# A change to a kernel

A Trainium2 kernel in Tile for eight cores. Each change is traced through the code before it is run; then its result is given, and at the end why.

## The inputs

From the reference program:

~~~python
D_MODEL = 1024
BATCH = 1
SEQ = 1024
DEPTH = 1
CTX_LEN = 256
GRID_W = 64
HEAD_DIM = 64
GQA_HEADS = 8
GQA_KV_HEADS = 2
GQA_GROUP = GQA_HEADS // GQA_KV_HEADS
DIFF_HEADS = 4
DIFF_V_DIM = 2 * HEAD_DIM
MIX_WIDTH = GQA_HEADS * HEAD_DIM + DIFF_HEADS * DIFF_V_DIM
A_Q_COLS = GQA_HEADS * HEAD_DIM
A_KV_COLS = GQA_KV_HEADS * HEAD_DIM
B_QK_COLS = DIFF_HEADS * 2 * HEAD_DIM
B_V_COLS = DIFF_HEADS * DIFF_V_DIM
QKV_COLS = A_Q_COLS + 2 * A_KV_COLS + 2 * B_QK_COLS + B_V_COLS
Q_BLOCK = 128
ROPE_THETA = 10000.0
N_EXPERTS = 32
TOP_K = 4
D_FF = D_MODEL
SWIGLU_ALPHA = 1.702
SWIGLU_LIMIT = 7.0
EXPERT_BLOCK = 128
N_MOD = 6
EPS = 1e-6
kernel_name = 'hybrid_gqa_diffattn_moe_dit_layer'
_drawn_inputs = setup_float32
def setup_float32(seed: int = 0) -> dict:
    key = jax.random.key(0)
    ks = jax.random.split(key, 21)
    f32 = jnp.float32
    nrm = lambda k, shape, s: jax.random.normal(k, shape, f32) * s
    return {
        'x': nrm(ks[0], (BATCH, SEQ, D_MODEL), 1.0),
        'c': nrm(ks[1], (BATCH, D_MODEL), 1.0),
        'ctx': nrm(ks[2], (BATCH, CTX_LEN, D_MODEL), 1.0),
        'c_ctx': nrm(ks[3], (D_MODEL,), 1.0),
        'w_ada': nrm(ks[4], (DEPTH, D_MODEL, N_MOD * D_MODEL), 0.5 * D_MODEL ** -0.5),
        'b_ada': nrm(ks[5], (DEPTH, N_MOD * D_MODEL), 0.02),
        'g_attn': 1.0 + nrm(ks[6], (DEPTH, D_MODEL), 0.05),
        'w_qkv': nrm(ks[7], (DEPTH, D_MODEL, QKV_COLS), D_MODEL ** -0.5),
        'gqa_q_norm': 1.0 + nrm(ks[8], (DEPTH, HEAD_DIM), 0.05),
        'gqa_k_norm': 1.0 + nrm(ks[9], (DEPTH, HEAD_DIM), 0.05),
        'diff_lambda': nrm(ks[10], (DEPTH, 4, HEAD_DIM), 0.1),
        'diff_subln': 1.0 + nrm(ks[11], (DEPTH, DIFF_V_DIM), 0.05),
        'w_o': nrm(ks[12], (DEPTH, MIX_WIDTH, D_MODEL), MIX_WIDTH ** -0.5),
        'g_ffn': 1.0 + nrm(ks[13], (DEPTH, D_MODEL), 0.05),
        'w_router': nrm(ks[14], (DEPTH, D_MODEL, N_EXPERTS), D_MODEL ** -0.5),
        'b_router': nrm(ks[15], (DEPTH, N_EXPERTS), 0.01),
        'w_in': nrm(ks[16], (DEPTH, N_EXPERTS, D_MODEL, 2 * D_FF), D_MODEL ** -0.5),
        'b_in': nrm(ks[17], (DEPTH, N_EXPERTS, 2 * D_FF), 0.02),
        'w_out': nrm(ks[18], (DEPTH, N_EXPERTS, D_FF, D_MODEL), D_FF ** -0.5),
        'b_out': nrm(ks[19], (DEPTH, N_EXPERTS, D_MODEL), 0.02),
        'g_final': 1.0 + nrm(ks[20], (D_MODEL,), 0.05),
    }
def setup_float32(seed=0):
    import zlib
    import numpy as np
    out = dict(_drawn_inputs(seed))
    spreads = {}
    factors = {'g_attn': 5.981,
     'gqa_q_norm': 8.0,
     'gqa_k_norm': 8.0,
     'diff_lambda': 3.655,
     'diff_subln': 3.831,
     'b_router': 21.079,
     'b_in': 23.407,
     'b_out': 29.661,
     'g_ffn': 3.292}
    for name, (base, spread) in spreads.items():
        noise = np.random.default_rng([zlib.crc32(name.encode()), seed]).standard_normal(out[name].shape)
        drawn = base * np.exp(spread * noise) if base else spread * noise
        out[name] = __import__('jax').numpy.asarray(drawn.astype(out[name].dtype))
    for name, factor in factors.items():
        out[name] = (out[name] * factor).astype(out[name].dtype)
    return out
def setup_inputs():
    return {k: jnp.asarray(v).astype(jnp.bfloat16) for k, v in setup_float32(0).items()}
~~~

## The kernel

This version passes the check below. Parts that the changes do not touch are left out, as marked.

~~~python
import math
import numpy as np
import concourse.bass as bass
from concourse import mybir
from concourse.engine_type import EngineType
F32 = mybir.dt.float32
BF = mybir.dt.bfloat16
FR = mybir.dt.float32r
F16 = mybir.dt.float16
U32 = mybir.dt.uint32
I32 = mybir.dt.int32
ALU = mybir.AluOpType
AF = mybir.ActivationFunctionType
AX = mybir.AxisListType
GROUPS = [list(range(8))]
EPS = 1e-6
TL = 64
CAP = 128 + TL
def input_shard_spec():
    ex = ("core_a", "core_b", "hbm")
    return {
        "w_in": (None, ex, None, None),
        "b_in": (None, ex, None),
        "w_out": (None, ex, None, None),
    }
def _tables():
    rows = 1024 // 64
    row = np.repeat(np.arange(rows, dtype=np.float32), 64)
    col = np.tile(np.arange(64, dtype=np.float32), rows)
    inv = 10000.0 ** (-np.arange(16, dtype=np.float32) / 16)
    ang = np.stack([row[:, None] * inv, col[:, None] * inv], axis=1).astype(np.float32)
    cos, sin = np.cos(ang), np.sin(ang)
    c = np.stack([cos, cos], axis=2).reshape(1024, 64)
    s = np.stack([-sin, sin], axis=2).reshape(1024, 64)
    f = lambda a: a.reshape(8, 128, 64).transpose(1, 0, 2).reshape(128, 512)
    return np.concatenate([f(c), f(s)], axis=1).astype(np.float32)
def _consts():
    p = np.arange(128, dtype=np.float32)[:, None]
    j = np.tile(np.arange(8, dtype=np.float32)[None, :], (128, 1))
    one = np.ones_like(p)
    h, t = p // 64, p % 64
    return np.concatenate(
        [
            np.eye(128, dtype=np.float32),
            np.tile(np.arange(1, CAP + 1, dtype=np.float32)[None, :], (128, 1)),
            np.triu(np.ones((128, 128), dtype=np.float32)),
            p + 1,
            128 * j,
            512 * h + t + 64 * j,
            1024 + p,
            2 * (1152 + p % TL),
            one,
            2 * one,
            0 * one,
            (p >= TL) * 1.0,
            CAP * (j[:, 0:6]),
        ],
        axis=1,
    ).astype(np.float32)
def kernel(tc, ins, outs):
    nc = tc.nc
    V, A, P, T, S = nc.vector, nc.scalar, nc.gpsimd, nc.tensor, nc.sync
    out = outs[0]
    x_in, ctx_in = ins["x"][0], ins["ctx"][0]
    w_ada, b_ada, w_qkv = ins["w_ada"][0], ins["b_ada"][0], ins["w_qkv"][0]
    w_in, w_out = ins["w_in"][0], ins["w_out"][0]
    b_in, b_out = ins["b_in"][0], ins["b_out"][0]
    tab = nc.inline_tensor(_tables(), name="rope_tab")
    cst_d = nc.inline_tensor(_consts(), name="const_tab")
    NCST = 128 + CAP + 128 + 17 + 6 + 6
    modrow_d = nc.dram_tensor("modrow", [32, 128], F32)
    h2_d = nc.dram_tensor("h2all", [1024, 1024], BF)
    y_d = nc.dram_tensor("ypart", [1280, 1024], BF)
    with tc.sbuf_pool(name="arena", bufs=1) as ar, tc.sbuf_pool(name="sm", bufs=1) as sm, tc.sbuf_pool(
        name="wk", bufs=2
    ) as wk:
        def at(name, shape, dt, off):
            return ar.tile(shape, dt, name=name, tag=name, offset=off)
        x_sb = at("x_sb", [128, 10, 1024], BF, 0)
        xT = at("xT", [128, 8, 1280], FR, 20480)
        wx = at("wx", [128, 8, 448], FR, 61440)
        wcx = at("wcx", [128, 8, 384], FR, 75776)
        wq = at("wq", [128, 8, 448], BF, 88064)
        rows = at("rows", [128, 10, 448], F32, 95232)
        TC = at("TC", [128, 8, 2, 64], F32, 113152)
        TS = at("TS", [128, 8, 2, 64], F32, 117248)
        wa1 = at("wa1", [128, 8, 256], BF, 127488)
        wa2 = at("wa2", [128, 8, 512], BF, 131584)
        qk = at("qk", [128, 10, 4, 64], FR, 143872)
        qT = [at(f"qT{c}", [128, 1024], FR, 154272 + 4096 * c) for c in range(2)]
        kT = [at(f"kT{c}", [128, 1280], FR, 162464 + 5120 * c) for c in range(2)]
        vec = sm.tile([18, 128], BF, name="vec")
        vec2 = sm.tile([76, 128], BF, name="vec2")
        gq = sm.tile([128, 2, 64], BF, name="gq")
        idf = sm.tile([128, 128], F32, name="idf")
        xo = sm.tile([128, 1024], BF, name="xo")
        tabs = at("tabs", [128, 2, 8, 64], F32, 139776)
        cst = sm.tile([128, NCST - 128], F32, name="cst")
        dl = sm.tile([128, 4, 64], BF, name="dl")
        subg = sm.tile([128, 128], BF, name="subg")
        brt = sm.tile([128, 32], BF, name="brt")
        wrt = sm.tile([128, 8, 32], BF, name="wrt")
        idb = sm.tile([128, 128], BF, name="idb")
        idr = sm.tile([128, 128], FR, name="idr")
        idh = sm.tile([128, 128], F16, name="idh")
        trih = sm.tile([128, 128], F16, name="trih")
        onesh = sm.tile([128, 128], F16, name="onesh")
        half = sm.tile([128, 32], F32, name="half")
        zt = at("zt", [128, 1024], BF, 121344)
        warm = sm.tile([128, 1], F32, name="warm")
        iota1 = cst[:, 0:CAP]
        C0 = CAP + 128
        pcol, jcol, rcol = cst[:, C0 : C0 + 1], cst[:, C0 + 1 : C0 + 9], cst[:, C0 + 9 : C0 + 17]
        spare, mulc, hadd = cst[:, C0 + 17 : C0 + 19], cst[:, C0 + 19 : C0 + 21], cst[:, C0 + 21 : C0 + 23]
        capr = cst[:, C0 + 23 : C0 + 29]
        vcol = sm.tile([128, 76], F32, name="vcol")
        vc = sm.tile([128, 18], F32, name="vc")
        va = sm.tile([128, 10, 65], F16, name="va")
        vb = sm.tile([128, 10, 129], F16, name="vb")
        lam = sm.tile([128, 1], F32, name="lam")
        ss = sm.tile([128, 10], F32, name="ss")
        rs = sm.tile([128, 10], F32, name="rs")
        mods = sm.tile([128, 8, 5], F32, name="mods")
        m2r = sm.tile([4, 128], F32, name="m2r")
        av = sm.tile([128, 2, 8], F32, name="av")
        shh = sm.tile([128, 2, 8], F16, name="shh")
        bx = at("bx", [128, 448], F32, 123392)
        bc = at("bc", [128, 384], F32, 125184)
        s2 = sm.tile([128, 10, 2], F32, name="s2")
        r2 = sm.tile([128, 10, 2], F32, name="r2")
        mxp = sm.tile([128, 2, 8, 3], F32, name="mxp")
        mxb = sm.tile([128, 16 + 128], BF, name="mxb")
        m1x = sm.tile([128, 5], F32, name="m1x")
        def rsqrt(dst, src, n, scale):
            tmp = wk.tile([128, n], F32, name="rsq", tag=f"rsq{n}")
            V.tensor_scalar(tmp[:], src, scale, EPS, op0=ALU.mult, op1=ALU.add)
            return P.tensor_tensor(dst, tmp[:], half[:, 0:n], ALU.pow)
        pid = S.partition_id()
        kv = pid // 4
        dh = pid // 2
        wo = at("wo", [128, 8, 1024], F16, 20480)
        wor = at("wor", [128, 8, 1024], BF, 123392)
        sh2r = at("sh2r", [8, 128], F32, 61440)
        sh2c = sm.tile([128, 8], FR, name="sh2c")
        lgc = sm.tile([128, 32], F32, name="lgc")
        rowb = at("rowb", [128, 4, 1024], F32, 36864)
        bo = at("bo", [32, 1024], BF, 53248)
        bof = at("bof", [32, 1024], FR, 55296)
        x1 = at("x1", [128, 1024], F32, 61440)
        gff = at("gff", [128, 1024], BF, 65536)
        gfi = at("gfi", [128, 1024], BF, 67584)
        chunks = {}
        def wsrc(e, kind, h):
            if kind < 2:
                return w_in[e, :, kind * 1024 + h * 512 : kind * 1024 + h * 512 + 512].rearrange("(k p) c -> p k c", p=128)
            return w_out[e, h * 512 : h * 512 + 512, :].rearrange("(k p) c -> p k c", p=128)
        def wshape(kind):
            return [128, 8, 512] if kind < 2 else [128, 4, 1024]
        wlist = [(e, kind, h) for e in range(4) for kind, h in ((0, 0), (1, 0), (0, 1), (1, 1), (2, 0), (2, 1))]
        def load_weights(i0, i1, after=None):
            for i in range(i0, i1):
                e, kind, h = wlist[i]
                chunks[wlist[i]] = at(f"wc{i}", wshape(kind), BF, 69632 + 8192 * (i % 10))
                ld = S.dma_start(out=chunks[wlist[i]][:], in_=wsrc(e, kind, h))
                if after is not None:
                    start_after(ld, after)
                    after = None
        def start_after(inst, other):
            tc.add_manual_dep(
                inst.ins,
                other.ins.name,
                mybir.DependencyInfo(mybir.DependencyClass.Sync, mybir.DependencyReason.DATA),
                reason="start",
            )
        def pool_late(*fs):
            with tc.issue_after(last_pool[0].ins):
                for f in fs:
                    f()
        last_pool = [None]
        ORDER = {EngineType.PE, EngineType.Activation, EngineType.DVE, EngineType.SP}
        with tc.manual_schedule(engines=ORDER):
            S.dma_start(out=vec[0:8, :], in_=ins["c"][0].rearrange("(a b) -> a b", b=128))
            A.dma_start(out=vec[8:16, :], in_=ins["c_ctx"][:].rearrange("(a b) -> a b", b=128))
            A.dma_start(out=idf[:], in_=cst_d[:, 0:128])
            wa1v = w_ada[:, bass.ds(pid * 256, 256)].rearrange("(k p) c -> p k c", p=128)
            S.dma_start(out=wa1[:, 0:4], in_=wa1v[:, 0:4])
            S.dma_start(out=vec[16:18, :], in_=b_ada[bass.ds(pid * 256, 256)].rearrange("(a b) -> a b", b=128))
            S.dma_start(out=wa1[:, 4:8], in_=wa1v[:, 4:8])
            S.dma_start(out=xo[:], in_=x_in[bass.ds(pid * 128, 128), :])
            A.dma_start(out=x_sb[:, 0:2, :], in_=ctx_in.rearrange("(t p) d -> p t d", p=128))
            wqv = w_qkv.rearrange("(k p) c -> p k c", p=128)
            def wq_load(lo, w, src):
                return S.dma_start(out=wq[:, :, lo : lo + w], in_=wqv[:, :, bass.ds(src, w)])
            wq_load(64, 64, kv * 64 + 512)
            wq_load(192, 64, pid * 64 + 1280)
            S.dma_start(out=vec2[0:8, :], in_=ins["g_attn"][0].rearrange("(a b) -> a b", b=128))
            wq_load(256, 64, kv * 64 + 640)
            wq_load(320, 128, dh * 128 + 1792)
            V.memset(warm[:], 0.0)
            V.memset(s2[:], 1.0)
            A.activation(warm[:], warm[:], AF.Exp)
            P.memset(half[:], -0.5)
            P.memset(onesh[:], 1.0)
            P.memset(zt[:], 0.0)
            for c in range(2):
                V.memset(qT[c][64:128, :].bitcast(F32), 0.0)
                P.memset(kT[c][64:128, :].bitcast(F32), 1.0)
            V.tensor_copy(idb[:], idf[:])
            V.tensor_copy(idr[:], idf[:])
            psa = tc.psum_pool(name="psa", bufs=1, reuse_waits="tile")
            pp = psa.__enter__()
            banks = dict(tp=(0, 1), mm=(2, 7), qkv=(3, 4), tq=(5, 6), sp=(0, 1, 2), st=(3, 4, 5), s3=(3, 4, 5, 0, 1), th=(6, 7), po=(6, 7), pe=(2, 3, 4, 6), fl=(7,), u=(2,), a=(7,), b=(0, 1), h=(2, 3), c=(4,))
            turn = {}
            def pt_(name, shape, dt, tag):
                k = turn[tag] = turn.get(tag, -1) + 1
                bk = banks[tag]
                return pp.tile(shape, dt, name=f"{name}_{tag}{k}", tag=f"{name}_{tag}{k}", offset=2048 * bk[k % len(bk)])
# ... lines 218 to 220 left out
            e1 = sm.tile([128, 16], F32, name="e1")
# ... lines 222 to 224 left out
            sf = sm.tile([128, 2, 8], F32, name="sf")
            V.tensor_tensor(sf[:].rearrange("p v k -> p (v k)"), vc[:, 0:16], e1[:], ALU.mult)
            sc4 = sm.tile([128, 8, 4], BF, name="sc4")
# ... lines 228 to 235 left out
            m1s = sm.tile([128, 2, 4], F32, name="m1s")
# ... lines 237 to 241 left out
            A.activation(scr[:], xo[:], AF.Square, accum_out=m1x[:, 4:5])
            with tc.collective(replica_groups=GROUPS, shared_outs=[mods[:]], sems=1) as cc:
                inc = cc.remote_dma_broadcast_einops(mods[:], m1x[:], remote_sem=cc.sems[0], repeat="R p i -> S p R i")
                cc.wait_inc(cc.sems[0], inc, acquire=[mods[:]])
            d0 = wq_load(0, 64, pid * 64)
            start_after(d0, m1i)
            wq_load(128, 64, pid * 64 + 768)
            for i in range(4):
                S.dma_start(
# ... lines 251 to 255 left out
            S.dma_start(out=tabs[:], in_=tab[:, :].rearrange("p (a t f) -> p a t f", a=2, t=8))
            S.dma_start(out=vec2[8:12, :], in_=b_ada[bass.ds(pid * 512 + 2048, 512)].rearrange("(a b) -> a b", b=128))
            S.dma_start(out=vec2[12:76, :], in_=b_in.rearrange("e (a b) -> (e a) b", b=128))
            S.dma_start(out=wa2[:], in_=w_ada[:, bass.ds(pid * 512 + 2048, 512)].rearrange("(k p) c -> p k c", p=128))
            S.dma_start(out=cst[:], in_=cst_d[:, 128:NCST])
            S.dma_start(out=dl[:], in_=ins["diff_lambda"][0].partition_broadcast(128))
# ... lines 262 to 271 left out
            def xpose(t):
                tp = pt_("tp", [128, 8, 128], BF, "tp")
                for k in range(8):
                    T.transpose(tp[:, k, :], x_sb[:, t, k * 128 : k * 128 + 128], idb[:])
                (V.tensor_copy if t in (1, 4, 8) else A.copy)(xT[:, :, t * 128 : t * 128 + 128], tp[:])
# ... lines 277 to 283 left out
            md = sm.tile([128, 16, 2], F32, name="md")
# ... lines 285 to 290 left out
            def bias(v, bt, c0):
                bp = pt_("bp", [128, 448], F32, "mm")
                for k in range(8):
                    T.matmul(
                        bp[:, 0 : 448 - c0],
                        shh[:, v, k : k + 1].to_broadcast([128, 128]),
                        wq[:, k, c0:448],
                        start=k == 0,
                        stop=k == 7,
                    )
                V.tensor_copy(bt[:], bp[:, 0 : 448 - c0]) if v else A.copy(bt[:], bp[:, 0 : 448 - c0])
# ... lines 302 to 308 left out
            for k in range(8):
                if k < 2:
                    wxi = P.tensor_scalar(wx[:, k, :], wq[:, k, :], av[:, 0, k : k + 1], None, op0=ALU.mult)
                elif k < 5:
                    V.tensor_scalar(wx[:, k, :], wq[:, k, :], av[:, 0, k : k + 1], None, op0=ALU.mult)
                else:
# ... lines 315 to 331 left out
            def heads_t(t0, t1, chs, tag="tq"):
                n = t1 - t0
                for ch in chs:
                    tq = pt_("tq", [128, 512], F32, tag)
                    for j in range(n):
                        T.matmul(tq[0:64, j * 128 : j * 128 + 128], qk[:, t0 + j, ch, :], idr[:], start=True, stop=True)
                    off = (t0 if ch % 2 else t0 - 2) * 128
                    dst = (kT if ch % 2 else qT)[ch // 2]
                    A.copy(dst[0:64, off : off + n * 128], tq[0:64, 0 : n * 128])
# ... lines 341 to 372 left out
            jk = sm.tile([128, 64], F32, name="jk")
# ... lines 374 to 389 left out
            def norms(t0, t1):
                rsqrt(
                    r2[:, t0:t1].rearrange("p a b -> p (a b)"),
                    s2[:, t0:t1].rearrange("p a b -> p (a b)"),
                    2 * (t1 - t0),
                    1.0 / 64,
                )
            def rope_b(t0):
                u = t0 - 2
                rope(t0, 1, tabs[:, 0, u : u + 4].unsqueeze(2).to_broadcast([128, 4, 2, 64]), tabs[:, 1, u : u + 4])
            def rope_a(t0, mid=None):
                u = t0 - 2
                nv = rv[:, t0 : t0 + 4, 0:2, :]
                V.tensor_tensor(nv, nv, r2[:, t0 : t0 + 4].unsqueeze(3).to_broadcast([128, 4, 2, 64]), ALU.mult)
                rope(t0, 0, TC[:, u : u + 4], TS[:, u : u + 4], mid)
            def values(t0, t1):
                P.tensor_copy(va[:, t0:t1, 0:64], rv[:, t0:t1, 4, :])
                A.copy(vb[:, t0:t1, 0:128], rows[:, t0:t1, 320:448])
# ... lines 408 to 433 left out
            m2s = sm.tile([128, 4, 2], F32, name="m2s")
            V.tensor_copy(m2s[:], mp2[:])
            m2 = sm.tile([128, 4], F32, name="m2")
# ... lines 437 to 444 left out
            V.tensor_copy(m2r[:], m2p[:])
            with tc.collective(replica_groups=GROUPS, shared_outs=[modrow_d[:, :]], sems=1) as cc:
                inc = cc.remote_dma_broadcast_einops(
                    modrow_d[:, :], m2r[:], remote_sem=cc.sems[0], repeat="R i p -> S (R i) p"
                )
                cc.wait_inc(cc.sems[0], inc, acquire=[modrow_d[:, :]])
            xpose(9)
            project(6)
# ... lines 453 to 459 left out
            send = [sm.tile([128, 8, w], F16, name=f"send{w}") for w in (64, 128)]
            recv = [sm.tile([128, 8, w], F16, name=f"recv{w}") for w in (64, 128)]
# ... lines 462 to 492 left out
            def set_max(s):
                c, h = order[s]
                j = c * 8 + 4 * h
                V.tensor_reduce(mxb[:, 64 + j : 68 + j], mxp[:, c, 4 * h : 4 * h + 4, :], axis=AX.X, op=ALU.max)
            def use_max(s):
                c, h = order[s]
                j = c * 8 + 4 * h
                rp = pt_("rp", [128, 512], F32, "st")
                for n in range(4):
                    T.matmul(rp[:, n * 128 : n * 128 + 128], mxb[:, j + n : j + n + 128], idb[:], start=True, stop=True)
                A.mul(qT[c][64:65, h * 512 : h * 512 + 512], rp[64:65, :], -1.0)
            def weigh(s, kt):
                c, h = order[s]
                st = pt_("st", [128, 512], F32, "s3" if s == 3 else "st")
                T.matmul(
                    st[:], kT[c][:, kt * 128 : kt * 128 + 128], qT[c][:, h * 512 : h * 512 + 512], start=True, stop=True
                )
                A.activation(pts[s][:, kt, :], st[:], AF.Exp, scale=0.125)
            late = []
            pos = []
            def mix_v(s, i):
# ... lines 514 to 520 left out
                rec = wk.tile([128, 1], F32, name="rec", tag="rec")
                V.reciprocal(rec[:], po[:, dv : dv + 1])
                if s == 3 and i % 2:
                    A.mul(send[c][:, 4 * h + i, :], po[:, 0:dv], rec[:])
                elif s >= 2:
                    V.tensor_scalar(send[c][:, 4 * h + i, :], po[:, 0:dv], rec[:], None, op0=ALU.mult)
                else:
                    late.append((send[c][:, 4 * h + i, :], po[:, 0:dv], rec[:]))
            def scale_out():
                while late:
                    A.mul(*late.pop(0))
            def exchange(c, between=lambda: None):
                with tc.collective(replica_groups=GROUPS, shared_outs=[recv[c][:]], sems=1) as cc:
                    inc = cc.remote_dma_broadcast_einops(
                        recv[c][:], send[c][:], remote_sem=cc.sems[0], rearrange="R p S f -> S p R f"
                    )
                    between()
                    cc.wait_inc(cc.sems[0], inc, acquire=[recv[c][:]])
            mix = at("mix", [128, 1024], F16, 167584)
            mixT = at("mixT", [128, 8, 128], F16, 169632)
            dd = at("dd", [128, 4, 128], F32, 158368)
            sqd = at("sqd", [128, 4, 128], F32, 160416)
            s4 = sm.tile([128, 4], F32, name="s4")
            r4 = sm.tile([128, 4], F32, name="r4")
            A2 = rowb[:, 2, :]
            wrf = sm.tile([128, 8, 32], FR, name="wrf")
            def diff_stats():
                V.scalar_tensor_tensor(dd[:], recv[1][:, 1:8:2, :], lam[:], recv[1][:, 0:8:2, :], op0=ALU.mult, op1=ALU.add)
                V.tensor_tensor(sqd[:], dd[:], dd[:], ALU.mult)
                V.tensor_reduce(s4[:], sqd[:], axis=AX.X, op=ALU.add)
                rsqrt(r4[:], s4[:], 4, 1.0 / 128)
            def diff_mix():
                V.tensor_scalar(r4[:], r4[:], 1.0 - lam_init, None, op0=ALU.mult)
                for hh in range(4):
                    V.scalar_tensor_tensor(
                        mix[:, 512 + hh * 128 : 640 + hh * 128],
                        dd[:, hh, :],
                        r4[:, hh : hh + 1],
                        subg[:],
                        op0=ALU.mult,
                        op1=ALU.mult,
                    )
            pieces = [(s, j) for s in range(4) for j in range(10)]
            def more_max(n):
                for _ in range(n):
                    if pieces:
                        row_max(*pieces.pop(0))
# ... lines 568 to 582 left out
            def keep_warm(n):
                for _ in range(n):
                    T.matmul(keep[:], idr[:], kT[1][:, 0:512], start=True, stop=True)
# ... lines 586 to 591 left out
            lp = sm.tile([128, 2, 64], F32, name="lp")
            ls = sm.tile([128, 2], F32, name="ls")
# ... lines 594 to 655 left out
            gtok = sm.tile([128, 8, 4], F32, name="gtok")
# ... lines 657 to 660 left out
            def project_out(kk):
                mt = pt_("mt", [128, 4, 128], F16, "a")
                for k in range(4):
                    kx = 4 * kk + k
                    T.transpose(mt[:, k, :], mix[:, kx * 128 : kx * 128 + 128], idh[:])
                V.tensor_copy(mixT[:, 4 * kk : 4 * kk + 4], mt[:])
                for n in range(2):
                    for k in range(4 * kk, 4 * kk + 4):
                        T.matmul(
                            pws[n][:], mixT[:, k, :], wo[:, k, n * 512 : n * 512 + 512], start=False, stop=k == 3
                        )
# ... lines 672 to 677 left out
            s1 = sm.tile([128, 2], F32, name="s1")
            r1 = sm.tile([128, 1], F32, name="r1")
            sqx = at("sqx", [128, 1024], F32, 2048)
            lg = pt_("lg", [128, 32], F32, "c")
            for n in range(2):
                sl = slice(n * 512, n * 512 + 512)
                A.activation(sqx[:, sl], pws[n][:], AF.Square, accum_out=s1[:, n : n + 1])
                V.tensor_tensor(xa[:, sl], pws[n][:], A2[:, sl], ALU.mult)
# ... lines 686 to 693 left out
            for n in range(2):
                sl = slice(n * 512, n * 512 + 512)
                V.scalar_tensor_tensor(
                    h2b[n][:], xa[:, sl].bitcast(F32), r1[:], rowb[:, 1, sl], op0=ALU.mult, op1=ALU.add
# ... lines 698 to 702 left out
            with tc.collective(replica_groups=GROUPS, shared_outs=[h2_d[:, :], gtok[:]], sems=2) as cc:
                def send_h(n):
                    return cc.remote_dma_broadcast_einops(
                        h2_d[:, 512 * n : 512 * n + 512], h2b[n][:], remote_sem=cc.sems[0], repeat="R p f -> S (R p) f"
                    )
                h_in = [send_h(0)]
                lgs = sm.tile([128, 32], F32, name="lgs")
                V.scalar_tensor_tensor(lgs[:], lg[:], r1[:], lgc[:], op0=ALU.mult, op1=ALU.add)
                m8 = sm.tile([128, 8], F32, name="m8")
                V.max(m8[:], lgs[:])
                ngm = sm.tile([128, 1], F32, name="ngm")
                V.tensor_scalar(ngm[:], m8[:, 0:1], -1.0, None, op0=ALU.mult)
                ex = sm.tile([128, 32], F32, name="ex")
                A.activation(ex[:], lgs[:], AF.Exp, bias=ngm[:])
                gsum = sm.tile([128, 1], F32, name="gsum")
                V.scalar_tensor_tensor(ex[:], lgs[:], m8[:, 3:4], ex[:], op0=ALU.is_ge, op1=ALU.mult, accum_out=gsum[:])
                V.reciprocal(gsum[:], gsum[:])
                V.tensor_scalar(ex[:], ex[:], gsum[:], None, op0=ALU.mult)
                gates_in = cc.remote_dma_broadcast_einops(
                    gtok[:], ex[:], remote_sem=cc.sems[1], rearrange="R p (S e) -> S p R e", sizes=dict(e=4)
                )
                h_in.append(send_h(1))
                cc.wait_inc(cc.sems[1], gates_in, acquire=[gtok[:]])
                cc.wait_inc(cc.sems[0], sum(h_in), acquire=[h2_d[:, :]])
            psa.__exit__(None, None, None)
            bl1 = sm.tile([128, 32], F32, name="bl1")
# ... lines 729 to 735 left out
            ptok = sm.tile([128, 8, 4], F32, name="ptok")
            ptok2 = sm.tile([128, 8, 4], F32, name="ptok2")
            mskh = sm.tile([128, 9, 4], F16, name="mskh")
            P.memset(mskh[:, 8, :], 0.0)
            meta = sm.tile([128, 8, 4, 4], F16, name="meta")
            iota_h = sm.tile([128, CAP + TL], F16, name="iota_h")
            nrf = sm.tile([128, 1], F32, name="nrf")
            nri = sm.tile([128, 1], I32, name="nri")
            cnt = sm.tile([128, 4], F32, name="cnt")
            cmp6 = sm.tile([128, 6], F32, name="cmp6")
# ... lines 746 to 757 left out
            def pm_(name, shape, dt, tag):
                k = mturn[tag] = mturn.get(tag, -1) + 1
                bk = mbanks[tag]
                return pp.tile(shape, dt, name=f"{name}m{k}", tag=f"{name}m{k}", offset=2048 * bk[k % len(bk)])
# ... lines 762 to 777 left out
            def ew(name, shape, dt, off):
                uid[0] += 1
                return at(f"{name}_{uid[0]}", shape, dt, off)
            def slots(e, pt, base):
                sh = ew("S", [128, 8, CAP + TL], F16, base)
                for j in range(8):
                    V.tensor_scalar(sh[:, j, :], iota_h[:], pt[:, j, e : e + 1], None, op0=ALU.is_equal)
                return sh
            def small(name, e, shape, dt):
                if mode[0] == "m":
                    return sm.tile(shape, dt, name=f"{name}{e}")
                return wk.tile(shape, dt, name=name, tag="x" + name)
            def entries(e, sh):
# ... lines 791 to 796 left out
                ms = small("ms", e, [128, 2, 4], F32)
                if m < 128:
                    V.memset(ms[:, 1], 0.0)
                    V.tensor_copy(ms[:, 0], mpp[:, 0])
                    V.tensor_copy(ms[0:m, 1], mpp[0:m, 1])
                else:
                    V.tensor_copy(ms[:], mpp[:])
                gi = small("gi", e, [128, 2], F32)
                V.tensor_tensor(gi[:], ms[:, :, 0], ms[:, :, 1], ALU.add)
                ig = small("ig", e, [128, 2], U32)
                igi = V.tensor_scalar(ig[:], gi[:], -1.0, 0.0, op0=ALU.add, op1=ALU.max)
                return ms, ig, igi
            def fetch(ig, base):
                xg = []
                for b, n in ((0, 128), (1, TL)):
                    xg.append(ew("xg", [128, 1024], BF, base + 4096 + 2048 * b))
                    P.indirect_dma_start(
                        out=xg[b][0:n, :],
                        out_offset=None,
                        in_=h2_d[:, :],
                        in_offset=bass.IndirectOffsetOnAxis(ap=ig[0:n, b : b + 1], axis=0),
                    )
                return xg
            def targets(e, ms):
                un = small("un", e, [128, 2], F32)
                V.scalar_tensor_tensor(un[:], ms[:, :, 0], 0.0, spare, op0=ALU.is_equal, op1=ALU.mult)
                rw = small("rw", e, [128, 2], F32)
                V.tensor_tensor(rw[:], ms[:, :, 3], mulc, ALU.mult)
                V.tensor_tensor(rw[:], rw[:], un[:], ALU.add)
                isx = small("isx", e, [128, 2], U32)
                V.tensor_tensor(isx[:], rw[:], hadd, ALU.add)
                hg = small("hg", e, [128, 2], F32)
                V.tensor_scalar(hg[:], ms[:, :, 2], 0.5, None, op0=ALU.mult)
                return isx, hg
            def columns(xg, base):
                xgT = ew("xgT", [128, 8, CAP], BF, base + 8192)
                for kk in range(2):
                    tpx = pm_("tpx", [128, 4, CAP], BF, "tx")
                    for b, n in ((0, 128), (1, TL)):
                        for k in range(4):
                            kx = kk * 4 + k
                            T.transpose(
                                tpx[:, k, 128 * b : 128 * b + n], xg[b][0:n, kx * 128 : kx * 128 + 128], idb[0:n, 0:n]
                            )
                    (A.copy if kk else V.tensor_copy)(xgT[:, kk * 4 : kk * 4 + 4, :], tpx[:])
                return xgT
            def hidden(e, f, getw, xgT, act):
                h, fo = f // 4, (f % 4) * 128
                hp = pm_("hp", [128, 2, CAP], F32, "hp")
                for gl in range(2):
                    w = getw(gl, h)
                    for k in range(8):
                        T.matmul(hp[:, gl, :], w[:, k, fo : fo + 128], xgT[:, k, :], start=k == 0, stop=k == 7)
                xgl = wk.tile([128, CAP], F32, name="xgl")
                V.tensor_scalar(
                    xgl[:], hp[:, 0, :], vcol[:, 12 + e * 16 + f : 13 + e * 16 + f], 7.0, op0=ALU.add, op1=ALU.min
                )
                th = wk.tile([128, CAP], F32, name="th")
                A.activation(th[:], xgl[:], AF.Tanh, scale=0.851)
                xl = wk.tile([128, CAP], F32, name="xl")
                V.tensor_scalar(xl[:], hp[:, 1, :], bl1[:, e * 8 + f : e * 8 + f + 1], 8.0, op0=ALU.add, op1=ALU.min)
                tt = wk.tile([128, CAP], F32, name="tt")
                V.scalar_tensor_tensor(tt[:], th[:], 1.0, xgl[:], op0=ALU.add, op1=ALU.mult)
                V.scalar_tensor_tensor(act[:, f, :], xl[:], -6.0, tt[:], op0=ALU.max, op1=ALU.mult)
            def scatter(view, idx, src):
                P.indirect_dma_start(
                    out=view,
                    out_offset=bass.IndirectOffsetOnAxis(ap=idx, axis=0),
                    in_=src,
                    in_offset=None,
                    compute_op=ALU.add,
                )
            def out_main(e, getw, act, tg):
                isx, hg = tg
                yb = ew("yb", [128, 1024], BF, 18432)
                for n in range(2):
                    sl = slice(n * 512, n * 512 + 512)
                    yp = pm_("yp", [128, 512], F32, "yp")
                    for f in range(8):
                        T.matmul(yp[:], act[:, f, 0:128], getw(2, f // 4)[:, f % 4, sl], start=f == 0, stop=f == 7)
                    V.scalar_tensor_tensor(yb[:, sl], yp[:], hg[:, 0:1], rowb[:, 3, sl], op0=ALU.mult, op1=ALU.mult)
                scatter(y_d[:, :], isx[:, 0:1], yb[:])
            def out_tail(e, getw, act, tg):
                isx, hg = tg
                yp = pm_("yp", [128, 512], F32, "yp")
                for f in range(8):
                    for n in range(2):
                        T.matmul(
                            yp[n * TL : n * TL + TL, :],
                            act[:, f, 128:CAP],
                            getw(2, f // 4)[:, f % 4, n * 512 : n * 512 + 512],
                            start=f == 0,
                            stop=f == 7,
                            tile_position=(0, n * TL),
                        )
                yb = ew("yb", [128, 512], BF, 16384)
                m = 2 * TL
                V.scalar_tensor_tensor(yb[0:m, :], yp[0:m, :], hg[0:m, 1:2], gt2t[0:m, :], op0=ALU.mult, op1=ALU.mult)
                scatter(y_d[:, :].rearrange("r (h f) -> (r h) f", h=2), isx[0:m, 1:2], yb[0:m, :])
            x1c = [sm.tile([128, 512], F32, name=f"x1c{c}") for c in range(2)]
            gt2t = sm.tile([128, 512], F32, name="gt2t")
            gfc = sm.tile([128, 512], BF, name="gfc")
            pair = sm.tile([128, 128], F32, name="pair")
            for h in range(2):
                q, sl = slice(64 * h, 64 * h + 64), slice(512 * h, 512 * h + 512)
                pool_late(
                    lambda: P.tensor_copy(gt2t[h * TL : h * TL + TL, :], rowb[h * TL : h * TL + TL, 3, sl]),
                    lambda: P.tensor_copy(gfc[q, :], gfi[q, sl]),
                    lambda: P.tensor_tensor(pair[:, 64 * h : 64 * h + 64], idf[:, 0:64], idf[:, 64:128], ALU.add),
                )
            lists, shs = {}, {}
            xgs = {}
            def plan(e):
                lists[e] = entries(e, shs[e] if e in shs else slots(e, ptok, 20480 + 4096 * e))
            plan(0)
            xgs[0] = fetch(lists[0][1], 0)
            plan(1)
            xgs[1] = fetch(lists[1][1], 154272)
            load_weights(8, 24, lists[1][2])
            gtp = pm_("gtp", [32, 128], F32, "mp")
            T.transpose(gtp[:], ex[:], idf[:])
            exT = at("exT", [32, 128], FR, 59392)
            A.copy(exT[:], gtp[:])
            A.copy(bof[:], bo[:])
            plan(2)
            xgT = columns(xgs[0], 0)
            shs[3] = slots(3, ptok, 20480 + 4096 * 3)
            for e in range(4):
                base = 154272 if e % 2 else 0
                nb = 0 if e % 2 else 154272
                def getw(kind, h):
                    return chunks[e, kind, h]
                act = ew("act", [128, 8, CAP], BF, base + 11264)
                for f in range(8):
                    hidden(e, f, getw, xgT, act)
                    if e == 0 and f == 1:
                        plan(3)
                    if f == 1 and e in (1, 2):
                        xgs[e + 1] = fetch(lists[e + 1][1], nb)
                    if f == 3 and e == 1:
                        V.tensor_reduce(nrf[:], cnt[:], axis=AX.X, op=ALU.max)
                        V.tensor_scalar(cmp6[:], capr, nrf[:], None, op0=ALU.is_lt)
                        V.tensor_reduce(nrf[:], cmp6[:], axis=AX.X, op=ALU.add)
                        V.tensor_copy(nri[:], nrf[:])
                    if f == 2:
                        tg = targets(e, lists[e][0])
                    if e == 0 and f in (3, 4):
                        sl = slice(f % 3 * 512, f % 3 * 512 + 512)
                        gbp = pm_("gbp", [128, 512], F32, "mp")
                        T.matmul(gbp[:], exT[:], bof[:, sl], start=True, stop=True)
                        gbs = ew("gbs", [128, 512], F32, 14336 + 2048 * (f % 3))
                        V.tensor_tensor(gbs[:], gbp[:], rowb[:, 3, sl], ALU.mult)
                        P.tensor_tensor(x1[:, sl], x1[:, sl], gbs[:], ALU.add)
                    if e == 1 and f in (0, 2, 6, 7):
                        c, h = f // 6, (f // 2) % 2 if f < 6 else f - 6
                        A.dma_start(
                            out=x1c[c][64 * h : 64 * h + 64, :],
                            in_=x1[64 * c : 64 * c + 64, 512 * h : 512 * h + 512],
                        )
                if e == 3:
                    out_tail(e, getw, act, tg)
                    out_main(e, getw, act, tg)
                else:
                    xgT = columns(xgs[e + 1], nb)
                    out_main(e, getw, act, tg)
                    out_tail(e, getw, act, tg)
            nr = nc.values_load(nri[0:1, 0:1], min_val=0, max_val=6)
            mode[0] = "x"
            with tc.If(nr > 1):
                V.tensor_copy(ptok2[:], ptok[:])
                with tc.For_i(1, nr):
                    V.tensor_scalar(ptok2[:], ptok2[:], -float(CAP), None, op0=ALU.add)
                    for e in range(4):
                        cur = {}
                        def getw(kind, h):
                            if (kind, h) not in cur:
                                if (kind, h) != (1, h) and kind < 2 or (kind, h) == (2, 0):
                                    cur.clear()
                                w = ew("wf", wshape(kind), BF, 20480 + 8192 * (kind % 2 if kind < 2 else h))
                                S.dma_start(out=w[:], in_=wsrc(e, kind, h))
                                cur[kind, h] = w
                            return cur[kind, h]
                        b2 = 154272
                        ms2, ig2, _ = entries(e, slots(e, ptok2, b2))
                        x2 = columns(fetch(ig2, b2), b2)
                        tg2 = targets(e, ms2)
                        act = ew("act", [128, 8, CAP], BF, b2 + 11264)
                        for f in range(8):
                            hidden(e, f, getw, x2, act)
                        out_main(e, getw, act, tg2)
                        out_tail(e, getw, act, tg2)
            wf = pm_("wf", [128, 512], F32, "hp")
            for _ in range(26):
                T.matmul(wf[:], idb[:], gff[:, 0:512], start=True, stop=True)
            psm.__exit__(None, None, None)
            pst = tc.psum_pool(name="pst", bufs=2, reuse_waits="tile")
            pp = pst.__enter__()
            yrs = [at(f"yr{c}", [128, 8, 512], BF, 20480 + 8192 * c) for c in range(2)]
            obs = [at(f"ob{c}", [128, 512], BF, 8192 + 1024 * c) for c in range(2)]
            fins = [at(f"fin{c}", [128, 8, 512], BF, 36864 + 8192 * c) for c in range(2)]
            s9 = sm.tile([128, 2], F32, name="s9")
            r9 = sm.tile([128, 2], F32, name="r9")
            with tc.collective(replica_groups=GROUPS, shared_outs=[y[:] for y in yrs], sems=2) as cc:
                incs = []
                for c in range(2):
                    incs.append(
                        sum(
                            cc.remote_dma_broadcast_einops(
                                yrs[c][64 * h : 64 * h + 64],
                                y_d[512 * c : 512 * c + 512, 512 * h : 512 * h + 512],
                                remote_sem=cc.sems[c],
                                rearrange="R (S t) f -> S t R f",
                                sizes=dict(t=64),
                            )
                            for h in range(2)
                        )
                    )
                for c in range(2):
                    cc.wait_inc(cc.sems[c], incs[c], acquire=[yrs[c][:]])
            fin_block = tc.collective(replica_groups=GROUPS, shared_outs=[y[:] for y in fins], sems=2)
            cc = fin_block.__enter__()
            f_in = []
            yfs = [pp.tile([128, 512], F32, name="yf", tag="yf") for _ in range(2)]
            def total(c, r0, r1):
                for r in range(r0, r1):
                    T.matmul(yfs[c][:], idb[:], yrs[c][:, r, :], start=r == 0, stop=r == 7)
            total(0, 0, 8)
            total(1, 0, 4)
            for c in range(2):
                V.tensor_tensor(x1c[c][:], x1c[c][:], yfs[c][:], ALU.add)
                sq = at(f"sq{c}", [128, 512], F32, 4096 + 2048 * c)
                A.activation(sq[:], x1c[c][:], AF.Square, accum_out=s9[:, c : c + 1])
                xo9 = at(f"xo9{c}", [128, 512], F32, 2048 * c)
                V.tensor_tensor(xo9[:], x1c[c][:], gfc[:], ALU.mult)
                sp = pp.tile([128, 1], F32, name="sp9", tag="sp9")
                T.matmul(sp[:], pair[:], s9[:, c : c + 1], start=True, stop=True)
                if c == 0:
                    total(1, 4, 8)
                rsqrt(r9[:, c : c + 1], sp[:], 1, 1.0 / 1024)
                V.tensor_scalar(obs[c][:], xo9[:], r9[:, c : c + 1], None, op0=ALU.mult)
                f_in.append(
                    cc.remote_dma_broadcast_einops(
                        fins[c][:], obs[c][:], remote_sem=cc.sems[c], repeat="R p f -> S p R f"
                    )
                )
            for c in range(2):
                cc.wait_inc(cc.sems[c], f_in[c], acquire=[fins[c][:]])
            fin_block.__exit__(None, None, None)
            ov = out[0].rearrange("(r c t) (h f) -> c h t r f", c=2, t=64, h=2)
            for c in range(2):
                for h in range(2):
                    (S, A)[h].dma_start(out=ov[c, h], in_=fins[c][64 * h : 64 * h + 64])
            pst.__exit__(None, None, None)
~~~

## The check

Each version is built for the chip and then run in the instruction-level simulator with its race detector on. The run must end, and the outputs must be finite and agree with the reference within bounds. A version can fail by a data race, a semaphore race, a deadlock, NaN or inf, wrong values, a read of memory that it has not written, or a refusal by the build. The simulator fills memory that was never written with NaN and refuses most reads of bytes that still belong to an earlier tile. Tile gives a tile its slot at its first write; tiles of one tag take their slots in the order in which the code first writes them, while other ready work may be reordered; a deadlock over slots is found when the kernel is built. The race detector takes semaphore waits and drains, with what follows from them, as order. Queue order serves between TensorE's matmuls and transposes, except in the row-tile case below; on another engine it does not order a compute instruction's write after an earlier compute instruction's read, whatever the distance. It also counts as data races, when nothing orders them, two engines on one PSUM bank and 32-partition quadrant, reads included; two matmuls from different row tiles of one tiling mode into one bank and quadrant; and two Pool instructions in which different Q7 cores both read or both write the same 16 partitions, the cores being counted from each operand's start partition. A wait on an engine's compute instruction covers its earlier compute instructions. Most reads of SBUF or PSUM bytes last written under another tensor's name are refused, padding included.

## Change 1, to the kernel above

~~~diff
--- before.py
+++ after.py
@@ -3,6 +3,7 @@
 import concourse.bass as bass
 from concourse import mybir
 from concourse.engine_type import EngineType
+from concourse.replica_groups import CoreAddress, get_dma_mask_from_physical, logical_to_physical_core_id
 F32 = mybir.dt.float32
 BF = mybir.dt.bfloat16
 FR = mybir.dt.float32r
@@ -13,6 +14,9 @@
 AF = mybir.ActivationFunctionType
 AX = mybir.AxisListType
 GROUPS = [list(range(8))]
+def route(a, b):
+    pa, pb = logical_to_physical_core_id(a, 0), logical_to_physical_core_id(b, 0)
+    return CoreAddress.from_physical(pb), get_dma_mask_from_physical(pa, pb)
 EPS = 1e-6
 TL = 64
 CAP = 128 + TL
@@ -1034,16 +1038,33 @@
                     total(1, 4, 8)
                 rsqrt(r9[:, c : c + 1], sp[:], 1, 1.0 / 1024)
                 V.tensor_scalar(obs[c][:], xo9[:], r9[:, c : c + 1], None, op0=ALU.mult)
-                f_in.append(
-                    cc.remote_dma_broadcast_einops(
-                        fins[c][:], obs[c][:], remote_sem=cc.sems[c], repeat="R p f -> S p R f"
-                    )
-                )
+                for arm in tc.SwitchCoreId([EngineType.Pool], n=128):
+                    rank = arm.logical % 8
+                    if rank:
+                        to, mask = route(arm.logical, arm.logical - rank)
+                        cc.remote_dma(
+                            fins[c][:, rank, :],
+                            obs[c][:],
+                            remote_sem=cc.sems[c],
+                            pid=to.pnc,
+                            routing_id=to.rid,
+                            dma_engine_mask=mask,
+                        )
+                    elif c == 0:
+                        cc.wait_entry_barrier(synchronizes=[y[:] for y in fins])
             for c in range(2):
-                cc.wait_inc(cc.sems[c], f_in[c], acquire=[fins[c][:]])
+                for arm in tc.SwitchCoreId([EngineType.Pool], n=128):
+                    if arm.logical % 8 == 0:
+                        cc.wait_inc(
+                            cc.sems[c],
+                            sum(bin(route(arm.logical + r, arm.logical)[1]).count("1") for r in range(1, 8)),
+                            acquire=[fins[c][:]],
+                        )
             fin_block.__exit__(None, None, None)
             ov = out[0].rearrange("(r c t) (h f) -> c h t r f", c=2, t=64, h=2)
             for c in range(2):
                 for h in range(2):
-                    (S, A)[h].dma_start(out=ov[c, h], in_=fins[c][64 * h : 64 * h + 64])
+                    q = slice(64 * h, 64 * h + 64)
+                    (S, A)[h].dma_start(out=ov[c, h, :, 0], in_=obs[c][q])
+                    (S, A)[h].dma_start(out=ov[c, h, :, 1:8], in_=fins[c][q, 1:8])
             pst.__exit__(None, None, None)
~~~

### Trace

**Step 1. The diff, hunk by hunk.**
- Imports: adds `CoreAddress`, `get_dma_mask_from_physical` and `logical_to_physical_core_id`. No buffer.
- `route(a, b)`: Python only. It gives the destination address and a DMA engine mask.
- Send: the broadcast of `obs[c]` into `fins[c]` on every core becomes, per `c`, a 128-arm Pool switch. Arms with `rank = arm.logical % 8` of 1 to 7 call `cc.remote_dma` into `fins[c][:, rank, :]` of core `arm.logical - rank`. The rank 0 arm calls `wait_entry_barrier` at `c == 0`. `cc.sems[c]` is involved.
- Wait: `wait_inc` for `fins[c]` now stands only in arms with `arm.logical % 8 == 0`, with a popcount sum as its target.
- Output: each of four DMAs becomes two, one from `obs[c][q]` to block `r = 0` and one from `fins[c][q, 1:8]` to blocks 1 to 7.

No PSUM bank, pool tag or tile shape changes.

**Step 2. Shapes and row mapping of the output DMAs.**
`ov = out[0].rearrange("(r c t) (h f) -> c h t r f", c=2, t=64, h=2)` has r=8, t=64 and f=512. `ov[c, h, :, 0]` is [64, 512], and `obs[c][q]` is 64 partitions by 512, so they match. `ov[c, h, :, 1:8]` is [64, 7, 512], and `fins[c][q, 1:8]` is [64, 7, 512]. All are BF, so the SP and ACT queues cast nothing.

The first trip is c=0, h=0 with q=0:64. The last is c=1, h=1 with q=64:128. The row for sender r, chunk c, token t is `128r + 64c + t`. Before the change, `repeat="R p f -> S p R f"` put sender R in column R of `fins`. The new column `rank` is the same index. On core 0, column 0 would be its own data, and `obs` holds exactly that. The mapping is right for rank 0.

**Step 3. Is the address legal on the sender?**
`fins[c][:, rank, :]` is [128, 512] and `obs[c][:]` is [128, 512]. For arm 1, `route(1, 0)`; for arm 7, `route(7, 0)`; for arm 9, rank 1, `route(9, 8)`. Each goes to the first core of its group of eight. Both ends are SBUF with the partition in dim 0, as the Trainium skill's SBUF page requires. This closes.

**Step 4. Do the semaphore counts agree?**
Seven cores send to rank 0 for each `c`. The wait asks for `sum(bin(route(arm.logical + r, arm.logical)[1]).count("1") for r in range(1, 8))`, which is one count per set bit of each sender's mask. The sender passes the very mask from `route(arm.logical, arm.logical - rank)`, so with arm.logical = r the arguments are identical.

Does a `remote_dma` with a mask raise the remote semaphore by its number of engines? The Trainium skill's DMA page says that each participating engine's last descriptor posts +1, but its rule that SWDGE always totals 16 concerns ordinary copies; for a masked remote DMA it does not say. The target is consistent with one increment per engine. `sems=2` gives each `c` its own semaphore, so the chunks do not mix. No fault follows from printed lines.

**Step 5. Order of the sends against their neighbours.**
`obs[c]` is written by `V.tensor_scalar(obs[c][:], ...)` before the switch and is read by the Pool send. Tile traces that access and adds the wait. The Pool neighbour is the `pow` inside `rsqrt`, which `obs` depends on. For c=1, rank 0's arm emits nothing.

The removed `wait_inc` on cores 1 to 7 covered only their own `fins`. The entry barrier is waited on explicitly on rank 0, with `synchronizes=[y[:] for y in fins]`. Whether the sender's `remote_dma` itself waits for the entry is not printed. No certain race follows. The output DMA's read of `obs` and the remote send's read are both reads.

**Step 6. Who writes `fins` on each core before the output DMAs read it?**
The output lines `(S, A)[h].dma_start(out=ov[c, h, :, 1:8], in_=fins[c][q, 1:8])` stand outside any switch, so every core runs them.

Core 0: columns 1 to 7 of both tiles are written by the seven senders and awaited by `wait_inc`. Column 0 is never written and not read. This is sound.

Core 1, as a first trip: its arm has rank 1, and it sends into core 0's column 1. Does any core send to core 1? Every `to` is `arm.logical - rank`, which for the eight cores is always 0. So nothing writes `fins[0]` or `fins[1]` on core 1. Core 4 and core 7 are the same. The arms of `wait_inc` exclude them as well, so nothing is awaited there.

What do those bytes hold? `fins0` is at 36864 and takes 8 × 512 × 2 = 8192 bytes, ending at 45056. `fins1` ends at 53248. `rowb` is `at("rowb", [128, 4, 1024], F32, 36864)`, 16384 bytes, also ending at 53248. The two `fins` tiles lie exactly over `rowb`. `rowb` is read by `hidden`'s followers (`out_main` uses `rowb[:, 3, sl]`), and `A2 = rowb[:, 2, :]`, so it was filled. Do the other late tiles cover this range? `yrs` occupies 20480 to 36864 and stops there. The overflow weights `wf` reach 20480 + 16384 = 36864 and also stop.

So on cores 1 to 7 the bytes last carry the name `rowb`, while the read names `fins`. The check refuses such a read. `shared_outs` declares the tiles as targets; no printed line makes that declaration a write of the bytes.

**Step 7. Correctness of the outputs of cores 1 to 7.**
Even if the read were let through, core 1 would store its own `obs[c]`, which is rows 128 + 64c + t, into block `r = 0` by `out=ov[c, h, :, 0]`. It would store `rowb` bits, read as BF, into blocks 1 to 7. Those outputs would be wrong or not finite. Only if the check takes core 0's output alone would this be harmless, and the check's text does not restrict it to one core.

**Step 8. Remaining places.**
The switches touch only Pool, and the wait sits before `fin_block.__exit__`. Cores 1 to 7 wait on no count that never comes, and rank 0 receives all seven sends, so no hang shows. Space is unchanged.

**Step 9. Weighing.**
The gather into rank 0 is consistent in shape, column and count. The unconditional read of `fins[c][q, 1:8]` on the seven other cores has no writer under that name on any schedule, and the bytes still belong to `rowb`. It precedes any comparison of values, so it ranks above the wrong outputs of step 7. What remains uncertain is whether the tools hold the other seven cores to it. The forecast is a refused read of another tile's data.

Verdict before the run: it reads memory that it has not written, or goes out of bounds (chance of passing: 33 in 100).

### Result

The version read memory that it had not written, or went out of bounds.

~~~text
concourse.bass_interp.WorkerFailure: Worker process crashed during simulation: 2 (exit code 1), 4 (exit code 1), 5 (exit code 1), 6 (exit code 1), 7 (exit code 1), 8 (exit code 1)
Worker 2 raised RuntimeError: Attempt to read data for sbuf tensor fin0_4207 (id: 576) accessed memory that's potentially conflicting with
- rowb_162 (line 82, id: 63)
(The other workers' errors are in this exception's `raised`, and on stderr.)
~~~

## Trying a fix

Step 6 found this: worker 2 reads `fin0_4207` in the unconditional `fins[c][q, 1:8]` store, while those bytes still belong to `rowb_162`. A repair can give the stores the condition of the gather, `arm.logical % 8 == 0`; zeroing `fins` would store meaningless rows.

~~~diff
--- before.py
+++ after.py
@@ -1063,8 +1063,10 @@
             fin_block.__exit__(None, None, None)
             ov = out[0].rearrange("(r c t) (h f) -> c h t r f", c=2, t=64, h=2)
-            for c in range(2):
-                for h in range(2):
-                    q = slice(64 * h, 64 * h + 64)
-                    (S, A)[h].dma_start(out=ov[c, h, :, 0], in_=obs[c][q])
-                    (S, A)[h].dma_start(out=ov[c, h, :, 1:8], in_=fins[c][q, 1:8])
+            for arm in tc.SwitchCoreId([EngineType.SP, EngineType.Activation], n=128):
+                if arm.logical % 8 == 0:
+                    for c in range(2):
+                        for h in range(2):
+                            q = slice(64 * h, 64 * h + 64)
+                            (S, A)[h].dma_start(out=ov[c, h, :, 0], in_=obs[c][q])
+                            (S, A)[h].dma_start(out=ov[c, h, :, 1:8], in_=fins[c][q, 1:8])
             pst.__exit__(None, None, None)
~~~

Only a core that received the seven blocks now reads `fins`, so no other core touches the bytes of `rowb`. On that core the stores follow the join of the Pool switch and wait for the largest announced count, to which the join pads. The risks are a second switch on SP and Activation, a wrong mask count that the crash hid, and a check that wants the output of every core, which now stays unwritten on seven of them. Chance of passing: 64 in 100.

The patched version passed the check.

The run confirms that seven cores may leave `out` unwritten and that a switch on SP and Activation builds; the patched version was not run on a chip. The patch cures the fault: the stores run where the blocks arrive. It keeps the gather and adds no wait, but gives up any output on ranks 1 to 7. No other printed line reads `fins`. That zeroing would store meaningless rows is reasoned.

## Why change 1 failed

The deciding rule comes from the check's text: most reads of SBUF or PSUM bytes last written under another tensor's name are refused. In the kernel before the change `repeat="R p f -> S p R f"` filled all eight columns of `fins` on every core, so a store outside any switch was safe.

On a chip the read would return stale `rowb` bits and spoil only those cores' outputs; rank 0's seven columns are received and awaited. So only the checker objects (chip not run).

The trace in hindsight. The forecast was right. Step 6 decided it, by the true cause; its byte ranges recount correctly.

Step 6 is false in "so nothing is awaited there": the output DMAs come after the join, so they wait for the largest count over the arms, which the join pads on the other arms. They wait, but no data has come.

Step 7's doubt is settled by the pass: the patched version stores nothing on ranks 1 to 7, and the check does not hold that against it. Step 4's engine count and step 5's entry order were left open on unprinted behaviour; the pass shows no fault in either in the simulator.

To carry over. When a broadcast to all cores becomes a gather to one, check every unconditional read of the receive tile on the other cores: ask who writes those bytes there, and which tile's name they last carried.
